# A change to a kernel

A Trainium2 kernel in raw Bass. Each change is traced through the code before it is run; then its result is given, and at the end why.

## The inputs

From the reference program:

~~~python
D_MODEL = 1024
BATCH = 1
SEQ = 512
DEPTH = 1
N_META = 16
ATT_HEADS = 8
ATT_KV_HEADS = 2
ATT_HEAD_DIM = 64
ATT_REP = ATT_HEADS // ATT_KV_HEADS
WINDOW = 128
BLOCK = 128
GLA_HEADS = 4
GLA_DK = 64
GLA_DV = 128
GLA_RANK = 16
GLA_TAU = 16.0
GLA_CHUNK = 64
N_DIR = 2
ATT_WIDTH = ATT_HEADS * ATT_HEAD_DIM
ATT_KV_WIDTH = ATT_KV_HEADS * ATT_HEAD_DIM
GLA_QK_WIDTH = GLA_HEADS * GLA_DK
GLA_WIDTH = GLA_HEADS * GLA_DV
MIX_WIDTH = ATT_WIDTH + GLA_WIDTH
PROJ_WIDTHS = (ATT_WIDTH, ATT_KV_WIDTH, ATT_KV_WIDTH, GLA_QK_WIDTH, GLA_QK_WIDTH, GLA_WIDTH, GLA_WIDTH, N_DIR * GLA_RANK)
IN_WIDTH = sum(PROJ_WIDTHS)
SPLIT_POINTS = tuple(int(v) for v in np.cumsum(PROJ_WIDTHS)[:-1])
D_FF = 2816
LN_EPS = 1e-5
DN_ALPHA = (2.0 * DEPTH) ** 0.25
DN_BETA = (8.0 * DEPTH) ** -0.25
kernel_name = "hymba_swa_gla_macaron_deepnorm_encoder"
_drawn_inputs = setup_inputs
def setup_inputs(seed: int = 0) -> dict:
    key = jax.random.key(seed)
    ks = jax.random.split(key, 24)
    nrm = jax.random.normal
    f32 = jnp.float32
    def gain(k, shape):
        return 1.0 + 0.02 * nrm(k, shape, f32)
    def small(k, shape, s=0.02):
        return s * nrm(k, shape, f32)
    return {
        'x': nrm(ks[0], (BATCH, SEQ, D_MODEL), f32),
        'meta_tokens': nrm(ks[1], (N_META, D_MODEL), f32),
        'ln_in_g': gain(ks[2], (D_MODEL,)),
        'ln_in_b': small(ks[3], (D_MODEL,)),
        'ffn1_ln_g': gain(ks[4], (DEPTH, D_MODEL)),
        'ffn1_ln_b': small(ks[5], (DEPTH, D_MODEL)),
        'ffn1_w_gate': nrm(ks[6], (DEPTH, D_MODEL, D_FF), f32) * D_MODEL ** -0.5,
        'ffn1_w_up': nrm(ks[7], (DEPTH, D_MODEL, D_FF), f32) * D_MODEL ** -0.5,
        'ffn1_w_down': nrm(ks[8], (DEPTH, D_FF, D_MODEL), f32) * (D_FF ** -0.5 * DN_BETA),
        'w_in': nrm(ks[9], (DEPTH, D_MODEL, IN_WIDTH), f32) * D_MODEL ** -0.5,
        'attn_sink': small(ks[10], (DEPTH, ATT_HEADS), 0.5),
        'gla_gate_w2': nrm(ks[11], (DEPTH, N_DIR, GLA_RANK, GLA_QK_WIDTH), f32) * GLA_RANK ** -0.5,
        'gla_gate_b': small(ks[12], (DEPTH, N_DIR, GLA_QK_WIDTH), 0.1),
        'gla_norm_g': gain(ks[13], (DEPTH, GLA_DV)),
        'w_out': nrm(ks[14], (DEPTH, MIX_WIDTH, D_MODEL), f32) * (MIX_WIDTH ** -0.5 * DN_BETA),
        'mix_ln_g': gain(ks[15], (DEPTH, D_MODEL)),
        'mix_ln_b': small(ks[16], (DEPTH, D_MODEL)),
        'ffn2_w_gate': nrm(ks[17], (DEPTH, D_MODEL, D_FF), f32) * D_MODEL ** -0.5,
        'ffn2_w_up': nrm(ks[18], (DEPTH, D_MODEL, D_FF), f32) * D_MODEL ** -0.5,
        'ffn2_w_down': nrm(ks[19], (DEPTH, D_FF, D_MODEL), f32) * (D_FF ** -0.5 * DN_BETA),
        'ffn2_ln_g': gain(ks[20], (DEPTH, D_MODEL)),
        'ffn2_ln_b': small(ks[21], (DEPTH, D_MODEL)),
    }
def setup_inputs(seed=0):
    import zlib
    import numpy as np
    out = dict(_drawn_inputs(seed))
    spreads = {}
    factors = {'attn_sink': 25.626,
     'gla_gate_b': 6.229,
     'gla_norm_g': 23.912,
     'mix_ln_g': 2.828,
     'mix_ln_b': 2.817,
     'ffn2_ln_g': 8.71,
     'ffn2_ln_b': 8.111}
    for name, (base, spread) in spreads.items():
        noise = np.random.default_rng([zlib.crc32(name.encode()), seed]).standard_normal(out[name].shape)
        drawn = base * np.exp(spread * noise) if base else spread * noise
        out[name] = __import__('jax').numpy.asarray(drawn.astype(out[name].dtype))
    for name, factor in factors.items():
        out[name] = (out[name] * factor).astype(out[name].dtype)
    return out
~~~

## The kernel

This version passes the check below. Parts that the changes do not touch are left out, as marked.

~~~python
from contextlib import ExitStack
import numpy as np
import concourse.bass as bass
from concourse import mybir
F32 = mybir.dt.float32
F16 = mybir.dt.float16
I32 = mybir.dt.int32
ALU = mybir.AluOpType
ACT = mybir.ActivationFunctionType
AX = mybir.AxisListType
LARGEST = bass.bass_isa.ReduceOp.max
P = 128
D_MODEL, SEQ, N_META = 1024, 512, 16
T = SEQ + N_META
HALF = T // 2
KD = D_MODEL // P
D_FF = 2816
KF = D_FF // P
HEADS, GROUPS, DH = 8, 2, 64
REP = HEADS // GROUPS
WINDOW = BLOCK = 128
NB = SEQ // BLOCK
G_HEADS, DK, DV, RANK, TAU = 4, 64, 128, 16, 16.0
N_DIR = 2
PAIRS = G_HEADS * DK // P
CH = 88
NCH = T // CH
MID = CH // 2
EPS = 1e-5
ALPHA = 2.0 ** 0.25
NEG = -1e30
EXP_LIMIT = 40.0 * TAU
SINK_COL = N_META
KEYS = T + 1
S_MID = N_META + 1 + 3 * BLOCK
S_END = N_META + 1 + 2 * BLOCK
S_META = N_META + 1 + BLOCK
MROW = 32
C_G = [0, 16, 32, 48]
C_B = [8, 24, 40, 56]
C_NORM = 64
C_GATE = 65
C_SINK = 69
C_SINKM = C_SINK + HEADS
N_PAR = C_SINKM + GROUPS
N_GU, N_DN = KF, KD
IN_COLS = [N_DIR * RANK + 2 * P] + [2 * P] * 8
N_IN, N_OUT = len(IN_COLS), KD // 2
GU = [0, N_GU + N_DN + N_IN + N_OUT]
DN = [GU[0] + N_GU, GU[1] + N_GU]
IN0 = DN[0] + N_DN
OUT0 = IN0 + N_IN
GU_COLS = 2 * KD * P
DN_COLS = KF * P
OUT_COLS = KD * 2 * P
SLOT = DN_COLS
N_CONST = 7
PRODUCTS = ((0, 0), (0, 1), (1, 0))
EXP_MASK = 0x7F800000
EXP_ONE = float(1 << 23)
EXP_TOP = 14
XF_GU, XF_IN, XF_INQ, XF_FOUND = [0, 2], 1, 3, 4
KF_A = KF - 2
HID, HID_B, MIX = [0, 3], [1, 4], 2
N_FOUND = 5
N_XF = XF_FOUND + N_FOUND
SHIFT_TILES = [4, 6, 4, 6]
SHIFT_SUMS = [sum(n - 1 for n in SHIFT_TILES[:L]) for L in range(5)]
HI_BESIDE = [0, 9, 18]
LO_BESIDE = [0, 8, 16]
B_STEPS = 9
def slopes():
    return [2.0 ** (-8.0 * (i + 1) / HEADS) for i in range(HEADS)]
def build(nc, xT, params, rel_mid, rel_first, bias_meta, ident_in, masks_in, reset_in, w2_in,
          gate, up, down, w_in, w_out, out):
    with ExitStack() as ctx:
        def sb(name, shape, dt=F32):
            return ctx.enter_context(nc.sbuf_tensor(name, shape, dt))
        def sem(name):
            return ctx.enter_context(nc.semaphore(name))
        PS = ctx.enter_context(nc.psum_tensor("PS", [P, 8, 512], F32))
        H = sb("H", [P, KD, T])
        X = sb("X", [P, KD, T])
        xs = sb("xs", [P, 2, KD, T], F16)
        stage = sb("stage", [P, 2, SLOT])
# ... lines 86 to 131 left out
        def part(pool, shape):
            buf, start, size = pools[pool]
            n = int(np.prod(shape[1:]))
            pools[pool][1] += n
            assert start + n <= size, (pool, start, n, size)
            ap = buf[0:shape[0], start:start + n]
            if len(shape) == 2:
                return ap
            names = "abcd"[:len(shape) - 1]
            return ap.rearrange(f"p ({' '.join(names)}) -> p {' '.join(names)}",
                                **{n: s for n, s in zip(names, shape[1:])})
# ... lines 143 to 152 left out
        V = part("X", [P, PAIRS, N_DIR, T])
# ... lines 154 to 169 left out
        PT = part("X", [P, GROUPS, 4, REP * BLOCK])
# ... lines 171 to 174 left out
        N_UNIT = 1 + NB * REP
# ... lines 176 to 178 left out
        def score_buf(n):
            return (scores, scores2)[n // 2 % 2].rearrange("p (a t) -> p a t", a=2)[:, n % 2, :]
# ... lines 181 to 225 left out
        res_ready_b = sem("res_ready_b")
# ... lines 227 to 275 left out
        def halves(ap):
            return ap.rearrange("p (h c) -> p h c", h=2)
        def pair(bank, rows=P):
            return PS[0:rows, bank:bank + 2, 0:HALF]
        def w_view(slot, part, kt, cols):
            return wsp[:, slot, part, 0:kt * cols].rearrange("p (k n) -> p k n", k=kt)
        Z = N_DIR * RANK
        TILES = ([("z", 0, 0, 0)] + [("g", i, i // 2, (Z if i < 2 else 0) + P * (i % 2)) for i in range(G_HEADS)]
# ... lines 284 to 286 left out
        LAST_OF = [max(n for n, t in enumerate(TILES) if t[2] == c) for c in range(N_IN)]
        GATES = [(j, d) for j in range(PAIRS) for d in range(N_DIR)]
        GATES_AFTER = {0: [0], 1: [1], 2: [2], 3: [3]}
        DECAYS_AT = {6: 0, 7: 1}
        UNITS = [(-1, 0)] + [(n, j) for n in range(NB) for j in range(REP)]
        def unit_keys(n):
            blocks = [0] if n < 0 else [b for b in (n - 1, n, n + 1) if 0 <= b < NB]
            lo, hi = SINK_COL + 1 + BLOCK * blocks[0], SINK_COL + 1 + BLOCK * (blocks[-1] + 1)
            runs = [(0, hi)] if blocks[0] == 0 else [(0, SINK_COL + 1), (lo, hi)]
            return runs, blocks
        def chunk(ap, c):
            return ap[..., CH * c:CH * (c + 1)]
        def unit_cols(u):
            return sum(hi - lo for lo, hi in unit_keys(UNITS[u][0])[0])
        def gate_col(q):
            j, d = GATES[q]
            return PAIRS * d + j
        x_sum, sq_sum = std, rstd
        delta, delta_sq = tmp_a[:, 0, :], tmp_a[:, 1, :]
        def add_tile(vector, engine, L, n):
            if n > 1:
                engine.wait_ge(x_summed, SHIFT_SUMS[L] + n - 1)
            vector.tensor_tensor(x_sum[:, :], X[:, 0, :] if n == 1 else x_sum[:, :], X[:, n, :], ALU.add).then_inc(x_summed, 1)
        block = ctx.enter_context(nc.Block())
        @block.sync
        def _(sp):
            def load_gu(f, m, slot):
                sp.dma_start(stage[:, slot, 0:KD * P], gate[f][m]).then_inc(w_loaded[slot], 16)
                sp.dma_start(stage[:, slot, KD * P:GU_COLS], up[f][m]).then_inc(w_loaded[slot], 16)
            def load_halves(src, slot, cols):
                h = cols // 2
                sp.dma_start(stage[:, slot, 0:h], src[:, 0:h]).then_inc(w_loaded[slot], 16)
                sp.dma_start(stage[:, slot, h:cols], src[:, h:cols]).then_inc(w_loaded[slot], 16)
# ... lines 320 to 322 left out
            for f in range(2):
                for m in range(2):
                    if f:
                        sp.wait_ge(w_ready, GU[f] + m - 1)
                    load_gu(f, m, (GU[f] + m) % 2)
                with sp.Fori(0, (N_GU - 2) // 2) as i:
                    for t in range(2):
                        sp.wait_ge(w_ready, GU[f] + 1 + t + 2 * i)
                        load_gu(f, 2 * i + 2 + t, (GU[f] + t) % 2)
                with sp.Fori(0, N_DN // 2) as i:
                    for t in range(2):
                        sp.wait_ge(w_ready, DN[f] - 1 + t + 2 * i)
                        load_halves(down[f][2 * i + t], (DN[f] + t) % 2, DN_COLS)
                if f == 0:
# ... lines 337 to 347 left out
        def _(pe):
            def shift_mean(L):
                pe.wait_ge(x_summed, SHIFT_SUMS[L + 1])
                for h in range(2):
                    mm = nc.tensor.matmul(PS[:, 6 + h, 0:HALF], ones[:, :], x_sum[:, h * HALF:(h + 1) * HALF], start=True, stop=True)
                mm.then_inc(mean_ready, 1)
# ... lines 354 to 371 left out
            def squares(L, src, first):
                if first:
                    pe.wait_ge(sq_summed, (KD - 2) * (L + 1))
                for h in range(2):
                    mm = nc.tensor.matmul(PS[:, 4 + h, 0:HALF], ones[:, :], src[:, h * HALF:(h + 1) * HALF],
                                          start=first, stop=not first)
                return mm
            def gu_tile(c, slot, m, s, f, first=False):
                pe.wait_ge(w_ready, c + 1)
                pe.wait_ge(hid_done, KF * f + m + 1)
                for g, k in [(g, k) for k in range(KD) for g in range(2)] if first else [(g, k) for g in range(2) for k in range(KD)]:
                    if first and g == 0:
                        pe.wait_ge(x_ready, 2 * KD * f + k + 1)
                    for wp, xp in PRODUCTS:
                        w = wsp[:, slot, wp, (g * KD + k) * P:(g * KD + k + 1) * P]
                        for h in range(2):
                            mm = nc.tensor.matmul(PS[:, 4 * s + 2 * g + h, 0:HALF], w, xs[:, xp, k, h * HALF:(h + 1) * HALF],
                                                  start=k == 0 and wp + xp == 0, stop=k == KD - 1 and wp == 1)
                mm.then_inc(gu_ready, 1)
            def res_tile(r, s, w, src, kt, k_sem=None, k0=0, norm=None, split_at=None, before_b=None):
                pe.wait_ge(res_done, r + 1)
                for k in range(kt):
# ... lines 394 to 402 left out
                    for wp, xp in PRODUCTS:
                        for h in range(2):
                            mm = nc.tensor.matmul(PS[:, 4 * b + 2 * s + h, 0:HALF], w(wp, k), src(xp, k)[:, h * HALF:(h + 1) * HALF],
                                                  start=k in (0, split_at) and wp + xp == 0,
                                                  stop=k + 1 in (kt, split_at) and wp == 1)
                mm.then_inc(res_ready if split_at is None else res_ready_b, 1)
            def ffn(f):
                for m in range(2):
# ... lines 411 to 414 left out
                def down_tile(c, slot, r, s, first=False, norm=None, before_b=None):
                    pe.wait_ge(w_ready, c + 1)
                    res_tile(r, s, lambda p, k: wsp[:, slot, p, k * P:(k + 1) * P], lambda p, k: hid_s[:, k, p, :], KF,
                             hs_ready if first else None, KF * f, norm, KF_A, before_b)
# ... lines 419 to 425 left out
                L = 2 * f + 1
# ... lines 427 to 449 left out
                def products(dst, cols, lhs_is_x, h=None):
                    for k in range(KD):
                        for wp, xp in PRODUCTS:
                            w = w_view(ci % 2, wp, KD, IN_COLS[c])[:, k, col:col + cols[0]]
                            x = xs[:, xp, k, cols[1]:cols[2]]
                            mm = nc.tensor.matmul(dst, x if lhs_is_x else w, w if lhs_is_x else x,
                                                  start=k == 0 and wp + xp == 0, stop=k == KD - 1 and wp == 1)
                    return mm
# ... lines 458 to 470 left out
            def gates(q):
                j, d = GATES[q]
                if q == 0:
                    pe.wait_ge(const_loaded, 16 * N_CONST)
                    pe.wait_ge(proj_done, 2 + 1)
                if q >= 2:
                    pe.wait_ge(gate_abs, q - 1)
                    pe.wait_ge(gate_min, q - 1)
                for h in range(2):
                    mm = nc.tensor.matmul(PS[:, 4 + 2 * (q % 2) + h, 0:HALF], w2[:, d, j * P:(j + 1) * P],
                                          zT[:, h * HALF:(h + 1) * HALF], start=True, stop=True)
                mm.then_inc(gate_ready, 1)
# ... lines 483 to 547 left out
            def gla_norm():
                for h in range(G_HEADS):
                    pe.wait_ge(o_sq, h + 1)
                    if h == 0:
                        pe.wait_ge(kx_done, PAIRS * NCH // 2)
                        pe.wait_ge(st_done, 2 * PAIRS * (NCH - 1))
                    if h >= 2:
                        pe.wait_ge(o_std, h - 1)
                    for x in range(2):
                        mm = nc.tensor.matmul(PS[:, 4 + 2 * (h % 2) + x, 0:HALF], ones_dv[:, :],
                                              tmp_a[:, h % 2, x * HALF:(x + 1) * HALF], start=True, stop=True)
                    mm.then_inc(o_ssum, 1)
# ... lines 560 to 594 left out
            def att_values(n):
# ... lines 596 to 602 left out
                for g in range(GROUPS):
                    dst = PS[DH * g:DH * (g + 1), 6 + (n + 1) % 2, 0:cols]
                    c = slice(DH * g, DH * (g + 1))
                    nc.tensor.matmul(dst, av[0:N_META, 0, c], PT[0:N_META, g, 0, 0:cols], start=True, stop=False)
                    for i, b in enumerate(blocks):
                        mm = nc.tensor.matmul(dst, av[:, 1 + b, c], PT[:, g, i + 1, 0:cols],
                                              start=False, stop=i == len(blocks) - 1)
# ... lines 610 to 628 left out
            for u in range(len(UNITS)):
                att_transposes(u)
                if u + 2 < len(UNITS):
                    att_scores(u + 2)
                if u == 0 or UNITS[u][1] == REP - 1:
                    att_values(UNITS[u][0])
            for n in range(KD):
# ... lines 636 to 643 left out
        def _(act):
# ... lines 645 to 652 left out
            def square(L, k):
                if L and k >= SHIFT_TILES[L]:
                    act.wait_ge(res_done, 2 + KD * (L - 1) + k + 1)
                else:
                    act.wait_ge(centred, KD * L + k + 1)
                if k >= 2:
                    act.wait_ge(sq_summed, (KD - 2) * L + max(1, k - 2))
                nc.scalar.activation(tmp_b[:, k % 2, :], X[:, k, :], ACT.Square).then_inc(squared, 1)
            def layer_norm(L):
# ... lines 662 to 670 left out
                for k in range(KD):
# ... lines 672 to 674 left out
                    if L < 3:
                        if L == 0 and k == 0:
                            act.wait_ge(b_step, B_STEPS)
                        nc.scalar.activation(xs[:, 0, k, :], X[:, k, :], ACT.Identity, scale=par_s[:, C_G[L] + k:C_G[L] + k + 1],
                                             bias=par_s[:, C_B[L] + k:C_B[L] + k + 1]).then_inc(x_hi, 1)
            def split_hi(c, slot, cols):
                act.wait_ge(w_scale, 4 * c + 3)
                nc.scalar.activation(wsp[:, slot, 0, 0:cols], stage[:, slot, 0:cols], ACT.Copy,
                                     scale=wscale[:, slot:slot + 1]).then_inc(w_hi, 1)
            def silu_tile(c, slot, m, s, f):
                act.wait_ge(gu_ready, KF * f + m + 1)
                act.wait_ge(out_scale, c + 1)
                nc.scalar.activation(halves(tmp_a[:, s, :]), pair(4 * s), ACT.Silu,
                                     scale=oscale[:, slot:slot + 1]).then_inc(silu_ready, 1)
            def ffn(f):
                with act.Fori(0, (N_GU - 2) // 2) as i:
                    for t in range(2):
                        c, slot = GU[f] + t + 2 * i, (GU[f] + t) % 2
                        split_hi(c + 1, 1 - slot, GU_COLS)
                        silu_tile(c, slot, 2 * i + t, t, f)
                def hidden_hi(first, last):
                    for m in range(first, last):
                        i = HID[f] if m < KF_A else HID_B[f]
                        if m in (0, KF_A):
                            act.wait_ge(h_step, 4 * i + 3)
                            act.wait_ge(hid_done, 2 + KF * f + (KF_A if m == 0 else KF))
                        if m >= 2:
                            act.wait_ge(hs_ready, KF * f + m - 1)
                        nc.scalar.activation(hid_s[:, m, 0, :], hid[:, m + 2, :], ACT.Copy,
                                             scale=hscale[:, i:i + 1]).then_inc(hs_hi, 1)
                for n, m in enumerate((KF_A, KF_A + 1)):
                    c = GU[f] + m
                    split_hi(c + 1, (c + 1) % 2, GU_COLS if m < KF - 1 else DN_COLS)
                    hidden_hi(HI_BESIDE[n], HI_BESIDE[n + 1])
                    silu_tile(c, c % 2, m, m % 2, f)
                hidden_hi(HI_BESIDE[2], KF)
                L = 2 * f + 1
                for q in range(N_DN):
                    c = DN[f] + q + 1
                    if q < N_DN - 1 or f == 0:
                        if q:
                            act.wait_ge(res_ready_b, KD * f + q)
                        split_hi(c, c % 2, DN_COLS if q < N_DN - 1 else KD * IN_COLS[0])
                    if q >= SHIFT_TILES[L]:
                        for k in range(0 if q == SHIFT_TILES[L] else q, q + 1):
                            square(L, k)
            def proj_out(n):
                kind, i, c, _ = TILES[n]
                bank = 2 * (n % 2)
                slot = (IN0 + c) % 2
                back = oscale[:, slot:slot + 1]
                def out(dst, src, func=ACT.Copy):
                    return nc.scalar.activation(dst, src, func, scale=back[0:src.shape[0]])
                act.wait_ge(proj_ready, n + 1)
                act.wait_ge(out_scale, IN0 + c + 1)
                if kind == "z":
                    last = out(halves(zT), pair(bank, Z))
# ... lines 732 to 745 left out
            def gates(q):
                act.wait_ge(gate_ready, q + 1)
                if q >= 2:
                    act.wait_ge(log_gate, q - 1)
                ln = tmp_a[:, q % 2, :]
                nc.scalar.activation(halves(ln), pair(4 + 2 * (q % 2)), ACT.Abs,
                                     bias=par[:, C_GATE + gate_col(q):C_GATE + gate_col(q) + 1]).then_inc(gate_abs, 1)
                act.wait_ge(gate_abs, q + 1)
                nc.scalar.activation(ln, ln, ACT.Exp, scale=-1.0).then_inc(gate_exp, 1)
                act.wait_ge(gate_exp, q + 1)
                nc.scalar.activation(ln, ln, ACT.Ln, bias=1.0).then_inc(gate_ln, 1)
# ... lines 757 to 772 left out
            def gla(j):
                for cc in range(NCH // 2):
                    n = j * (NCH // 2) + cc
                    act.wait_ge(kx_ready, n + 1)
                    nc.scalar.activation(kxT[:, 2 * cc:2 * cc + 2, :],
                                         PS[0:CH, 4 + n % 2, :].rearrange("p (s n) -> p s n", s=2), ACT.Copy).then_inc(kx_done, 1)
                for c in range(NCH):
                    n = j * NCH + c
                    act.wait_ge(o_ready, n + 1)
                    nc.scalar.activation(chunk(gO[:, 2 * j:2 * j + 2, :], c),
                                         PS[:, 4 + 2 * (n % 2):6 + 2 * (n % 2), 0:CH],
                                         ACT.Copy).then_inc(o_done, 1)
            def gla_norm():
                act.wait_ge(o_done, PAIRS * NCH)
                for h in range(G_HEADS):
                    if h >= 2:
                        act.wait_ge(o_ssum, h - 1)
                        act.wait_ge(o_rstd, h - 1)
                    nc.scalar.activation(tmp_a[:, h % 2, :], gO[:, h, :], ACT.Square).then_inc(o_sq, 1)
                    act.wait_ge(o_ssum, h + 1)
                    nc.scalar.activation(halves(tmp_b[:, h % 2, :]), pair(4 + 2 * (h % 2)), ACT.Sqrt,
                                         bias=eps[:, 0:1]).then_inc(o_std, 1)
            def att_exp(u):
                cols = unit_cols(u)
                for g in range(GROUPS):
                    i = 2 * u + g
                    act.wait_ge(s_max, i + 1)
                    p = score_buf(i)[:, 0:cols]
                    nc.scalar.activation(p, p, ACT.Exp, scale=-1.0, bias=smin[:, i:i + 1],
                                         accum_out=ssum[:, i:i + 1]).then_inc(p_exp, 1)
            def att_copy(u):
                n, j = UNITS[u]
                k = len(unit_keys(n)[1]) + 1
                act.wait_ge(pt_ready, 2 * u + 1)
                if n < 0:
                    act.wait_ge(o_final, G_HEADS)
                if n >= 0:
                    act.wait_ge(att_ready, n + 1)
                nc.scalar.activation(PT[:, 0, 0:k, j * P:(j + 1) * P],
                                     PS[:, 4, 0:k * P].rearrange("p (k n) -> p k n", n=P), ACT.Copy).then_inc(pt_act, 1)
            for k in range(KD):
                square(0, k)
                if k == 3:
                    split_hi(0, 0, GU_COLS)
            layer_norm(0)
            ffn(0)
            layer_norm(1)
            for n in range(len(TILES)):
                if n == 0 or n - 1 in LAST_OF:
                    c = IN0 + TILES[n][2] + 1
                    split_hi(c, c % 2, KD * 2 * P)
                    for q in GATES_AFTER.get(TILES[n][2] - 1, []):
                        gates(q)
# ... lines 826 to 841 left out
            for n in range(N_OUT):
                c = OUT0 + n + 1
                if n:
                    act.wait_ge(res_ready, KD + 2 * n)
                split_hi(c, c % 2, OUT_COLS if n < N_OUT - 1 else GU_COLS)
                if 2 * n >= SHIFT_TILES[2]:
                    for k in range(0 if 2 * n == SHIFT_TILES[2] else 2 * n, 2 * n + 2):
# ... lines 849 to 853 left out
        def _(dve):
            def centre(L):
                dve.wait_ge(mean_ready, L + 1)
                for k in range(KD):
                    x = halves((X if L == 0 or k < SHIFT_TILES[L] else H)[:, k, :])
                    nc.vector.scalar_tensor_tensor(x, pair(6), -float(KD) / SHIFT_TILES[L], x, ALU.mult, ALU.add).then_inc(centred, 1)
            def layer_norm(L):
# ... lines 861 to 867 left out
                def split_lo(k):
                    dve.wait_ge(x_hi, KD * L + k + 1)
                    nc.vector.scalar_tensor_tensor(xs[:, 1, k, :], H[:, k, :], xscale[:, L:L + 1], xs[:, 0, k, :],
                                                   ALU.mult, ALU.subtract).then_inc(x_ready, 1)
                for k in range(KD):
# ... lines 873 to 876 left out
                    nc.vector.tensor_tensor(X[:, k, :], X[:, k, :], rstd[:, :], ALU.mult).then_inc(normed, 1)
                    if k >= 2 and L < 3:
                        split_lo(k - 2)
                if L < 3:
                    split_lo(KD - 2)
                    split_lo(KD - 1)
            def scale_of(largest, e, neg, scale, inv, signal, at):
                nc.vector.tensor_scalar(e, largest.bitcast(I32), EXP_MASK, None, ALU.bitwise_and).then_inc(signal, 1)
                dve.wait_ge(signal, at + 1)
                nc.vector.tensor_scalar(neg, e, (EXP_TOP + 1) * EXP_ONE, -1.0, ALU.max, ALU.mult).then_inc(signal, 1)
                dve.wait_ge(signal, at + 2)
                nc.vector.tensor_scalar(scale.bitcast(I32), neg, (2 * 127 + EXP_TOP) * EXP_ONE, None, ALU.add).then_inc(signal, 1)
                nc.vector.tensor_scalar(inv.bitcast(I32), neg, -1.0, -EXP_TOP * EXP_ONE, ALU.mult, ALU.add).then_inc(signal, 1)
            def hidden_max(m):
                nc.vector.tensor_reduce(hmax[:, :].unsqueeze(2)[:, m, :], hid[:, m + 2, :], AX.X, ALU.max,
                                        apply_absolute_value=True).then_inc(h_max, 1)
            def chunk_max(c, slot, half_c, cols, tile=None, tile_at=0):
                one = slice(slot, slot + 1)
                if tile is not None:
                    dve.wait_ge(hid_done, 2 + tile_at + tile + 1)
                dve.wait_ge(w_loaded[slot], 32 * half_c + 32)
                nc.vector.tensor_reduce(cmax[:, one], stage[:, slot, 0:cols], AX.X, ALU.max,
                                        apply_absolute_value=True).then_inc(w_max, 1)
                if tile is not None:
                    hidden_max(tile)
            def split(c, slot, cols, xf=None, used=None):
                one = slice(slot, slot + 1)
                dve.wait_ge(w_all, c + 1)
                scale_of(call[:, one], cexp[:, one], cneg[:, one], wscale[:, one], winv[:, one], w_scale, 4 * c)
                if used is not None:
                    dve.wait_ge(proj_done, used)
                if xf is not None:
                    out_scale_of(c, slot, xf)
                dve.wait_ge(w_hi, c + 1)
                nc.vector.scalar_tensor_tensor(wsp[:, slot, 1, 0:cols], stage[:, slot, 0:cols], wscale[:, one],
                                               wsp[:, slot, 0, 0:cols], ALU.mult, ALU.subtract).then_inc(w_ready, 1)
            def out_scale_of(c, slot, xf):
                dve.wait_ge(w_scale, 4 * c + 4)
                nc.vector.tensor_tensor(oscale[:, slot:slot + 1], winv[:, slot:slot + 1], xinv[:, xf:xf + 1],
                                        ALU.mult).then_inc(out_scale, 1)
            def hidden_tile(m, slot, s, f):
                dve.wait_ge(silu_ready, KF * f + m + 1)
                nc.vector.scalar_tensor_tensor(halves(hid[:, m + 2, :]), pair(4 * s + 2), oscale[:, slot:slot + 1],
                                               halves(tmp_a[:, s, :]), ALU.mult, ALU.mult).then_inc(hid_done, 1)
            def residual_tile(n, s, r, slot, r_b=None):
                dve.wait_ge(res_ready, r + 1)
                sum_a = nc.vector.scalar_tensor_tensor(halves(X[:, n, :]), pair(2 * s), oscale[:, slot:slot + 1], halves(H[:, n, :]),
                                                       ALU.mult, ALU.add)
                if r_b is None:
                    sum_a.then_inc(res_done, 1)
                else:
                    sum_a.then_inc(res_a, 1)
                    dve.wait_ge(res_a, r_b + 1)
                    dve.wait_ge(res_ready_b, r_b + 1)
                    nc.vector.scalar_tensor_tensor(halves(X[:, n, :]), pair(4 + 2 * s), oscale_b[:, slot:slot + 1],
                                                   halves(X[:, n, :]), ALU.mult, ALU.add).then_inc(res_done, 1)
            def back_scale(i, share):
                one = slice(i, i + 1)
                dve.wait_ge(h_all, i + 1)
                scale_of(hall[:, one], hexp[:, one], hneg[:, one], hscale[:, one], hinv[:, one], h_step, 4 * i)
                dve.wait_ge(h_step, 4 * i + 4)
                nc.vector.tensor_scalar(xinv[:, XF_FOUND + i:XF_FOUND + i + 1], hinv[:, one], share, None, ALU.mult).then_inc(xf_done, 1)
            def ffn(f):
                def step(m):
                    c = GU[f] + m
                    last = m == KF - 1
                    cols = DN_COLS if last else GU_COLS
                    if m:
                        chunk_max(c + 1, (c + 1) % 2, (c + 1) // 2, cols, m - 1, KF * f)
                    split(c + 1, (c + 1) % 2, cols, None if last else XF_GU[f])
                    hidden_tile(m, c % 2, m % 2, f)
                def largest_hidden(i, first, last, reductions):
                    dve.wait_ge(h_max, (KF + 2) * f + last + reductions)
                    nc.vector.tensor_reduce(hm[:, i:i + 1], hmax[:, first:last], AX.X, ALU.max).then_inc(h_max, 1)
                def hidden_lo(first, last):
                    for m in range(first, last):
                        i = HID[f] if m < KF_A else HID_B[f]
                        dve.wait_ge(hs_hi, KF * f + m + 1)
                        nc.vector.scalar_tensor_tensor(hid_s[:, m, 1, :], hid[:, m + 2, :], hscale[:, i:i + 1], hid_s[:, m, 0, :],
                                                       ALU.mult, ALU.subtract).then_inc(hs_ready, 1)
                step(0)
                step(1)
                with dve.Fori(0, (N_GU - 4) // 2) as i:
                    for t in range(2):
                        m, c, slot = 2 + t + 2 * i, GU[f] + 2 + t + 2 * i, (GU[f] + t) % 2
                        chunk_max(c + 1, 1 - slot, (GU[f] + t + 3) // 2 + i, GU_COLS, m - 1, KF * f)
                        split(c + 1, 1 - slot, GU_COLS, XF_GU[f])
                        hidden_tile(m, slot, t, f)
                for n, m in enumerate((KF_A, KF_A + 1)):
                    c = GU[f] + m
                    cols = GU_COLS if n == 0 else DN_COLS
                    chunk_max(c + 1, (c + 1) % 2, (c + 1) // 2, cols, m - 1, KF * f)
                    if n == 0:
                        largest_hidden(HID[f], 0, KF_A, 0)
                    split(c + 1, (c + 1) % 2, cols, XF_GU[f] if n == 0 else None)
                    if n == 0:
                        back_scale(HID[f], 0.5 / ALPHA)
                    hidden_lo(LO_BESIDE[n], LO_BESIDE[n + 1])
                    hidden_tile(m, c % 2, m % 2, f)
                dve.wait_ge(hid_done, 2 + KF * (f + 1))
                hidden_max(KF - 1)
                largest_hidden(HID_B[f], KF_A, KF, 1)
                hidden_lo(LO_BESIDE[2], KF_A)
                back_scale(HID_B[f], 0.5 / ALPHA)
                hidden_lo(KF_A, KF)
                dve.wait_ge(xf_done, HID_B[f] + 1)
                for q in range(N_DN):
                    c = DN[f] + q
                    out_scale_of(c, c % 2, XF_FOUND + HID[f])
                    nc.vector.tensor_tensor(oscale_b[:, c % 2:c % 2 + 1], winv[:, c % 2:c % 2 + 1],
                                            xinv[:, XF_FOUND + HID_B[f]:XF_FOUND + HID_B[f] + 1],
                                            ALU.mult).then_inc(out_scale_b, 1)
                    if q < N_DN - 1 or f == 0:
                        cols, xf = (DN_COLS, None) if q < N_DN - 1 else (KD * IN_COLS[0], XF_IN)
                        chunk_max(c + 1, (c + 1) % 2, (c + 1) // 2, cols)
                        split(c + 1, (c + 1) % 2, cols, xf)
                    if q == SHIFT_TILES[2 * f + 1]:
                        centre(2 * f + 1)
                        dve.wait_ge(centred, KD * (2 * f + 2))
                    dve.wait_ge(out_scale, c + 1)
                    dve.wait_ge(out_scale_b, KD * f + q + 1)
                    residual_tile(q, q % 2, 2 * KD * f + q, c % 2, KD * f + q)
            def gates(q):
                j, d = GATES[q]
                v = V[:, j, d, :]
                lg = tmp_b[:, q % 2, :]
                dve.wait_ge(gate_abs, q + 1)
                nc.vector.tensor_scalar(halves(lg), pair(4 + 2 * (q % 2)), par[:, C_GATE + gate_col(q):C_GATE + gate_col(q) + 1],
# ... lines 1005 to 1030 left out
            def decayed(j, d):
                    q = N_DIR * j + d
                    dve.wait_ge(dec_exp, 4 * q + 1)
                    nc.vector.tensor_tensor(q_in[:, d, :], q_in[:, d, :], gqT[:, j, :], ALU.mult).then_inc(dec_dve, 1)
                    dve.wait_ge(dec_exp, 4 * q + 2)
                    nc.vector.tensor_tensor(k_in[:, d, :], k_in[:, d, :], gkT[:, j, :], ALU.mult).then_inc(dec_dve, 1)
# ... lines 1037 to 1068 left out
            def gla_norm():
                dve.wait_ge(o_done, PAIRS * NCH)
                for h in range(G_HEADS):
                    r = (std, rstd)[h % 2]
                    nc.vector.scalar_tensor_tensor(tmp_g[:, h % 2, :], gO[:, h, :], par[:, C_NORM:C_NORM + 1], sg[:, h, :],
                                                   ALU.mult, ALU.mult).then_inc(o_gated, 1)
                    dve.wait_ge(o_std, h + 1)
                    nc.vector.reciprocal(r[:, :], tmp_b[:, h % 2, :]).then_inc(o_rstd, 1)
                    dve.wait_ge(o_rstd, h + 1)
                    dve.wait_ge(o_gated, h + 1)
                    nc.vector.tensor_tensor(gO[:, h, :], tmp_g[:, h % 2, :], r[:, :], ALU.mult).then_inc(o_final, 1)
# ... lines 1080 to 1098 left out
            def att_recip(u):
                for g in range(GROUPS):
                    i = 2 * u + g
                    dve.wait_ge(p_exp, i + 1)
                    nc.vector.reciprocal(srec[:, i:i + 1], ssum[:, i:i + 1]).then_inc(p_rec, 1)
                if u >= 2:
                    dve.wait_ge(pt_ready, 2 * (u - 1))
                for g in range(GROUPS):
                    i = 2 * u + g
                    dve.wait_ge(p_rec, i + 1)
                    nc.vector.tensor_scalar(diag[:, u % 2, g, :], ident[:, :], srec[:, i:i + 1], None, ALU.mult).then_inc(diag_done, 1)
            def att_copy(u):
                n, j = UNITS[u]
                k = len(unit_keys(n)[1]) + 1
                dve.wait_ge(pt_ready, 2 * u + 2)
                if n >= 0:
                    dve.wait_ge(att_ready, n + 1)
                nc.vector.tensor_copy(PT[:, 1, 0:k, j * P:(j + 1) * P],
                                      PS[:, 5, 0:k * P].rearrange("p (k n) -> p k n", n=P)).then_inc(pt_dve, 1)
            def att_out(n):
                    dve.wait_ge(att_ready, n + 2)
                    o = PS[:, 6 + (n + 1) % 2, :]
                    if n < 0:
                        nc.vector.tensor_copy(mix[:, 0:REP, 0:N_META],
                                              o[:, 0:P].rearrange("p (r m) -> p r m", r=REP)[:, :, 0:N_META]).then_inc(att_done, 1)
                    else:
                        nc.vector.tensor_copy(mix[:, 0:REP, N_META + n * BLOCK:N_META + (n + 1) * BLOCK],
                                              o.rearrange("p (r m) -> p r m", r=REP)).then_inc(att_done, 1)
# ... lines 1127 to 1148 left out
            centre(0)
            chunk_max(0, 0, 0, GU_COLS)
            split(0, 0, GU_COLS, XF_GU[0])
            chunk_max(1, 1, 0, GU_COLS)
            layer_norm(0)
            ffn(0)
            chunk_max(IN0 + 1, (IN0 + 1) % 2, (IN0 + 1) // 2, KD * 2 * P)
            layer_norm(1)
            for i in range(N_IN):
                c = IN0 + i + 1
                if i:
                    chunk_max(c, c % 2, c // 2, KD * 2 * P)
                d = DECAYS_AT.get(i)
                if d is not None:
                    exponents(0, d)
                xf = None if i == N_IN - 1 else XF_INQ if i + 1 in (2, 6, 7) else XF_IN
                split(c, c % 2, KD * 2 * P, xf, 2 + LAST_OF[i - 1] + 1 if i else None)
                for q in GATES_AFTER.get(i - 1, []):
                    gates(q)
# ... lines 1168 to 1182 left out
            for u in range(len(UNITS)):
# ... lines 1184 to 1186 left out
                if u + 2 < len(UNITS):
                    att_max(u + 2)
                if u == 0 or UNITS[u][1] == REP - 1:
                    att_out(UNITS[u][0])
            dve.wait_ge(att_done, NB + 1)
# ... lines 1192 to 1194 left out
            nc.vector.tensor_reduce(hm[:, MIX:MIX + 1], mmax[:, :], AX.X, ALU.max).then_inc(m_max, 1)
            back_scale(MIX, 1.0 / ALPHA)
            for k in range(KD):
                dve.wait_ge(m_hi, k + 1)
# ... lines 1199 to 1201 left out
            for n in range(N_OUT):
                c = OUT0 + n
                out_scale_of(c, c % 2, XF_FOUND + MIX)
                last = n == N_OUT - 1
                cols = GU_COLS if last else OUT_COLS
                chunk_max(c + 1, (c + 1) % 2, (c + 1) // 2, cols)
                split(c + 1, (c + 1) % 2, cols, XF_GU[1] if last else None)
                if 2 * n == SHIFT_TILES[2]:
                    centre(2)
                    dve.wait_ge(centred, KD * 3)
                dve.wait_ge(out_scale, c + 1)
                for t in range(2):
                    residual_tile(2 * n + t, t, KD + 2 * n + t, c % 2)
            chunk_max(GU[1] + 1, (GU[1] + 1) % 2, (GU[1] + 1) // 2, GU_COLS)
            layer_norm(2)
            ffn(1)
            layer_norm(3)
        @block.gpsimd
        def _(pool):
            nc.gpsimd.memset(ones[:, :], 1.0 / D_MODEL).then_inc(ready0, 1)
            nc.gpsimd.memset(ones_dv[:, :], 1.0 / DV).then_inc(ready0, 1)
            nc.gpsimd.memset(eps[:, 0:1], EPS).then_inc(ready0, 1)
            nc.gpsimd.memset(eps[:, 1:2], EPS / ALPHA ** 2).then_inc(ready0, 1)
            nc.gpsimd.memset(kT[:, SINK_COL:SINK_COL + 1], 0.0).then_inc(ready0, 1)
            for n, s in enumerate((hid_done, hid_done, res_done, res_done, proj_done, proj_done)):
                nc.gpsimd.memset(credit[:, n:n + 1], 0.0).then_inc(s, 1)
            def over_all(c, slot):
                pool.wait_ge(w_max, c + 1)
                nc.gpsimd.partition_all_reduce(call[:, slot:slot + 1], cmax[:, slot:slot + 1], P, LARGEST).then_inc(w_all, 1)
            def add_squares(L, first, last):
                for n in range(first, last + 1):
                    pool.wait_ge(squared, KD * L + n + 1)
                    if n > 1:
                        pool.wait_ge(sq_summed, (KD - 2) * L + n - 1)
                    nc.gpsimd.tensor_tensor(sq_sum[:, :], tmp_b[:, 0, :] if n == 1 else sq_sum[:, :], tmp_b[:, n % 2, :],
                                            ALU.add).then_inc(sq_summed, 1)
            def add_tiles(L, first, last):
                for n in range(first, last + 1):
                    pool.wait_ge(res_done, 2 + KD * (L - 1) + n + 1)
                    add_tile(nc.gpsimd, pool, L, n)
            def shift_tiles(L):
                pool.wait_ge(delta_out, 2 * L + 1)
                for k in range(1, KD):
                    nc.gpsimd.tensor_tensor(X[:, k, :], X[:, k, :], delta, ALU.subtract).then_inc(shifted, 1)
            def hidden_chunks(f):
                for c in range(GU[f] + 2, DN[f] + 1):
                    over_all(c, c % 2)
                    if c == GU[f] + KF_A + 1:
                        pool.wait_ge(h_max, (KF + 2) * f + KF_A + 1)
                        over_all_h(HID[f])
                pool.wait_ge(h_max, (KF + 2) * (f + 1))
                over_all_h(HID_B[f])
            def down_chunks(f):
                L = 2 * f + 1
                for q in range(N_DN):
                    c = DN[f] + q + 1
                    if q < N_DN - 1 or f == 0:
                        over_all(c, c % 2)
                    if q == 1:
                        add_tiles(L, 1, 1)
                    elif 1 < q < SHIFT_TILES[L]:
                        add_tiles(L, q, q)
                    elif q >= SHIFT_TILES[L]:
                        if q < KD - 1:
                            add_squares(L, 1 if q == SHIFT_TILES[L] else q, q)
                if f == 0:
                    over_all(IN0 + 1, (IN0 + 1) % 2)
                shift_tiles(L)
            def over_all_h(i):
                nc.gpsimd.partition_all_reduce(hall[:, i:i + 1], hm[:, i:i + 1], P, LARGEST).then_inc(h_all, 1)
            pool.wait_ge(b_max, 1)
            nc.gpsimd.partition_all_reduce(ball[:, :], bmax[:, :], P, LARGEST).then_inc(b_all, 1)
# ... lines 1274 to 1282 left out
            def decays(j, dirs=range(N_DIR)):
                for d in dirs:
                    q = N_DIR * j + d
                    pool.wait_ge(dec_exp, 4 * q + 3)
                    nc.gpsimd.tensor_tensor(q_ex[:, d, :], q_ex[:, d, :], gqT[:, j, :], ALU.mult).then_inc(dec_pool, 1)
                    pool.wait_ge(dec_exp, 4 * q + 4)
                    nc.gpsimd.tensor_tensor(k_ex[:, d, :], k_ex[:, d, :], gkT[:, j, :], ALU.mult).then_inc(dec_pool, 1)
# ... lines 1290 to 1296 left out
            for src, dst in ((rel[:, S_MID:S_MID + S_END], bias_first), (rel[:, 0:S_MID], bias_mid)):
                for h, slope in enumerate(slopes()):
                    nc.gpsimd.tensor_scalar(dst[:, h, :], src, slope, None, ALU.mult).then_inc(rel_done, 1)
                pool.wait_ge(rel_done, HEADS if dst is bias_first else 2 * HEADS)
# ... lines 1301 to 1303 left out
            for n in range(N_OUT):
# ... lines 1305 to 1307 left out
                else:
                    add_squares(2, 1 if 2 * n == SHIFT_TILES[2] else 2 * n, min(2 * n + 1, KD - 2))
            over_all(GU[1] + 1, (GU[1] + 1) % 2)
            shift_tiles(2)
            hidden_chunks(1)
# ... lines 1313 to 1334 left out
def lay_out(x, meta_tokens, ln_in_g, ln_in_b, ffn1_ln_g, ffn1_ln_b, ffn1_w_gate, ffn1_w_up, ffn1_w_down,
            w_in, attn_sink, gla_gate_w2, gla_gate_b, gla_norm_g, w_out, mix_ln_g, mix_ln_b,
            ffn2_w_gate, ffn2_w_up, ffn2_w_down, ffn2_ln_g, ffn2_ln_b):
    def kcols(w):
        return w.reshape(-1, P, w.shape[1]).transpose(1, 0, 2)
    def chunks(w, cols):
        k = kcols(w)
        n = w.shape[1] // cols
        return k.reshape(P, -1, n, cols).transpose(2, 0, 1, 3).reshape(n, P, -1)
    tokens = np.concatenate([meta_tokens, x[0]], 0)
    arrays = {"xT": kcols(tokens.T).reshape(P, -1)}
    cols = [v.reshape(KD, P).T for v in (ln_in_g, ln_in_b, ffn1_ln_g, ffn1_ln_b, mix_ln_g, mix_ln_b, ffn2_ln_g, ffn2_ln_b)]
# ... lines 1347 to 1354 left out
    arrays["w2"] = w2
    for f, (g, u, dn) in enumerate([(ffn1_w_gate, ffn1_w_up, ffn1_w_down), (ffn2_w_gate, ffn2_w_up, ffn2_w_down)]):
        arrays[f"gate{f}"] = chunks(g[0], P)
        arrays[f"up{f}"] = chunks(u[0], P)
# ... lines 1359 to 1371 left out
def kernel(**inputs):
# ... lines 1373 to 1378 left out
    ap = {k: nc.dram_tensor(f"in_{k}", v.shape, F32, kind="ExternalInput").ap() for k, v in arrays.items()}
    out = nc.dram_tensor("out_T", (KD, P, SEQ), F32, kind="ExternalOutput").ap()
# ... lines 1381 to 1387 left out
~~~

## The check

Each version is built for the chip and then run in the instruction-level simulator with its race detector on. The run must end, and the outputs must be finite and agree with the reference within bounds. A version can fail by a data race, a semaphore race, a deadlock, NaN or inf, wrong values, a read of memory that it has not written, or a refusal by the build. The simulator fills memory that was never written with NaN and refuses most reads of bytes that still belong to an earlier tile.

## Change 1, to the kernel above

~~~diff
--- before.py
+++ after.py
@@ -66,8 +66,8 @@
 N_XF = XF_FOUND + N_FOUND
 SHIFT_TILES = [4, 6, 4, 6]
 SHIFT_SUMS = [sum(n - 1 for n in SHIFT_TILES[:L]) for L in range(5)]
-HI_BESIDE = [0, 9, 18]
-LO_BESIDE = [0, 8, 16]
+HI_STEPS = [0, 3, 9, KF_A]
+LO_STEPS = [0, 3, 5, 13]
 B_STEPS = 9
 def slopes():
     return [2.0 ** (-8.0 * (i + 1) / HEADS) for i in range(HEADS)]
@@ -702,18 +702,21 @@
                             act.wait_ge(hs_ready, KF * f + m - 1)
                         nc.scalar.activation(hid_s[:, m, 0, :], hid[:, m + 2, :], ACT.Copy,
                                              scale=hscale[:, i:i + 1]).then_inc(hs_hi, 1)
-                for n, m in enumerate((KF_A, KF_A + 1)):
-                    c = GU[f] + m
-                    split_hi(c + 1, (c + 1) % 2, GU_COLS if m < KF - 1 else DN_COLS)
-                    hidden_hi(HI_BESIDE[n], HI_BESIDE[n + 1])
-                    silu_tile(c, c % 2, m, m % 2, f)
-                hidden_hi(HI_BESIDE[2], KF)
+                c = GU[f] + KF_A
+                split_hi(c + 1, (c + 1) % 2, GU_COLS)
+                hidden_hi(HI_STEPS[0], HI_STEPS[1])
+                silu_tile(c, c % 2, KF_A, 0, f)
+                split_hi(c + 2, c % 2, DN_COLS)
+                hidden_hi(HI_STEPS[1], HI_STEPS[2])
+                silu_tile(c + 1, (c + 1) % 2, KF_A + 1, 1, f)
+                hidden_hi(HI_STEPS[2], HI_STEPS[3])
+                split_hi(c + 3, (c + 1) % 2, DN_COLS)
+                hidden_hi(KF_A, KF)
                 L = 2 * f + 1
                 for q in range(N_DN):
                     c = DN[f] + q + 1
-                    if q < N_DN - 1 or f == 0:
-                        if q:
-                            act.wait_ge(res_ready_b, KD * f + q)
+                    if 0 < q < N_DN - 1 or q and f == 0:
+                        act.wait_ge(res_ready_b, KD * f + q)
                         split_hi(c, c % 2, DN_COLS if q < N_DN - 1 else KD * IN_COLS[0])
                     if q >= SHIFT_TILES[L]:
                         for k in range(0 if q == SHIFT_TILES[L] else q, q + 1):
@@ -900,6 +903,9 @@
                 if tile is not None:
                     hidden_max(tile)
             def split(c, slot, cols, xf=None, used=None):
+                chunk_scale(c, slot, xf, used)
+                chunk_lo(c, slot, cols)
+            def chunk_scale(c, slot, xf=None, used=None):
                 one = slice(slot, slot + 1)
                 dve.wait_ge(w_all, c + 1)
                 scale_of(call[:, one], cexp[:, one], cneg[:, one], wscale[:, one], winv[:, one], w_scale, 4 * c)
@@ -907,6 +913,8 @@
                     dve.wait_ge(proj_done, used)
                 if xf is not None:
                     out_scale_of(c, slot, xf)
+            def chunk_lo(c, slot, cols):
+                one = slice(slot, slot + 1)
                 dve.wait_ge(w_hi, c + 1)
                 nc.vector.scalar_tensor_tensor(wsp[:, slot, 1, 0:cols], stage[:, slot, 0:cols], wscale[:, one],
                                                wsp[:, slot, 0, 0:cols], ALU.mult, ALU.subtract).then_inc(w_ready, 1)
@@ -962,23 +970,30 @@
                         chunk_max(c + 1, 1 - slot, (GU[f] + t + 3) // 2 + i, GU_COLS, m - 1, KF * f)
                         split(c + 1, 1 - slot, GU_COLS, XF_GU[f])
                         hidden_tile(m, slot, t, f)
-                for n, m in enumerate((KF_A, KF_A + 1)):
-                    c = GU[f] + m
-                    cols = GU_COLS if n == 0 else DN_COLS
-                    chunk_max(c + 1, (c + 1) % 2, (c + 1) // 2, cols, m - 1, KF * f)
-                    if n == 0:
-                        largest_hidden(HID[f], 0, KF_A, 0)
-                    split(c + 1, (c + 1) % 2, cols, XF_GU[f] if n == 0 else None)
-                    if n == 0:
-                        back_scale(HID[f], 0.5 / ALPHA)
-                    hidden_lo(LO_BESIDE[n], LO_BESIDE[n + 1])
-                    hidden_tile(m, c % 2, m % 2, f)
+                c, f0 = GU[f] + KF_A, KF * f
+                slot, other = c % 2, (c + 1) % 2
+                chunk_max(c + 1, other, (c + 1) // 2, GU_COLS, KF_A - 1, f0)
+                largest_hidden(HID[f], 0, KF_A, 0)
+                chunk_scale(c + 1, other, XF_GU[f])
+                back_scale(HID[f], 0.5 / ALPHA)
+                chunk_lo(c + 1, other, GU_COLS)
+                chunk_max(c + 2, slot, (c + 2) // 2, DN_COLS)
+                hidden_tile(KF_A, slot, 0, f)
+                chunk_scale(c + 2, slot)
+                hidden_lo(LO_STEPS[0], LO_STEPS[1])
+                chunk_lo(c + 2, slot, DN_COLS)
+                hidden_lo(LO_STEPS[1], LO_STEPS[2])
+                chunk_max(c + 3, other, (c + 3) // 2, DN_COLS, KF_A, f0)
+                hidden_tile(KF_A + 1, other, 1, f)
+                chunk_scale(c + 3, other)
+                hidden_lo(LO_STEPS[2], LO_STEPS[3])
                 dve.wait_ge(hid_done, 2 + KF * (f + 1))
                 hidden_max(KF - 1)
                 largest_hidden(HID_B[f], KF_A, KF, 1)
-                hidden_lo(LO_BESIDE[2], KF_A)
+                hidden_lo(LO_STEPS[3], KF_A)
                 back_scale(HID_B[f], 0.5 / ALPHA)
                 hidden_lo(KF_A, KF)
+                chunk_lo(c + 3, other, DN_COLS)
                 dve.wait_ge(xf_done, HID_B[f] + 1)
                 for q in range(N_DN):
                     c = DN[f] + q
@@ -986,7 +1001,7 @@
                     nc.vector.tensor_tensor(oscale_b[:, c % 2:c % 2 + 1], winv[:, c % 2:c % 2 + 1],
                                             xinv[:, XF_FOUND + HID_B[f]:XF_FOUND + HID_B[f] + 1],
                                             ALU.mult).then_inc(out_scale_b, 1)
-                    if q < N_DN - 1 or f == 0:
+                    if 0 < q < N_DN - 1 or q and f == 0:
                         cols, xf = (DN_COLS, None) if q < N_DN - 1 else (KD * IN_COLS[0], XF_IN)
                         chunk_max(c + 1, (c + 1) % 2, (c + 1) // 2, cols)
                         split(c + 1, (c + 1) % 2, cols, xf)
@@ -1244,7 +1259,7 @@
                 for k in range(1, KD):
                     nc.gpsimd.tensor_tensor(X[:, k, :], X[:, k, :], delta, ALU.subtract).then_inc(shifted, 1)
             def hidden_chunks(f):
-                for c in range(GU[f] + 2, DN[f] + 1):
+                for c in range(GU[f] + 2, DN[f] + 2):
                     over_all(c, c % 2)
                     if c == GU[f] + KF_A + 1:
                         pool.wait_ge(h_max, (KF + 2) * f + KF_A + 1)
@@ -1255,7 +1270,7 @@
                 L = 2 * f + 1
                 for q in range(N_DN):
                     c = DN[f] + q + 1
-                    if q < N_DN - 1 or f == 0:
+                    if 0 < q < N_DN - 1 or q and f == 0:
                         over_all(c, c % 2)
                     if q == 1:
                         add_tiles(L, 1, 1)
~~~

### Trace

1. The diff, hunk by hunk.
 - Constants: `HI_BESIDE`/`LO_BESIDE` become `HI_STEPS = [0, 3, 9, KF_A]` and `LO_STEPS = [0, 3, 5, 13]`.
 - ACT `ffn`: the two-trip loop is unrolled, with hidden tiles 0-2, 3-8 and 9-19, then chunk c+3, then 20-21. It touches `wsp` part 0, `hid_s` part 0, `tmp_a`, `w_hi`, `hs_hi` and `silu_ready`. The down loop skips the split at q = 0.
 - DVE `split` is cut into `chunk_scale` and `chunk_lo`.
 - DVE `ffn`: the tail is rescheduled. It touches `cmax`, `wscale`, `wsp` part 1, `hmax`, `hid_s` part 1, `w_max`, `w_scale`, `w_ready`, `hs_ready` and `hid_done`.
 - DVE down loop: q = 0 no longer prepares a chunk.
 - Pool `hidden_chunks` takes one more chunk (`DN[f] + 2` as range end), and `down_chunks` skips q = 0.

2. Numbers. KF = 22, KF_A = 20, KD = N_DN = 8, N_IN = 9 and N_OUT = 4, so GU = [0, 43] and DN = [22, 65]. For f = 0, c = 20, slot = 0 and other = 1. Chunks 21, 22 and 23 use slots 1, 0 and 1. For f = 1, c = 63 and chunks 64, 65 and 66 use slots 0, 1 and 0. `IN_COLS`, `HID[0] = 0` and `HID_B[0] = 1` are unchanged.

3. Does the split of `split` lose a wait? `split` calls `chunk_scale` and then `chunk_lo`, in the old order: `w_all`, `scale_of`, optional `proj_done`, optional `out_scale_of`, `w_hi`, then the low part. `one` is defined again in `chunk_lo`. All other callers behave as before, so this closes.

4. Chunk counts on Pool. `range(2, 24)` for f = 0 covers chunks 2 to 23. `down_chunks` then takes q = 1..7, that is chunks 24 to 30, and chunk 31 follows. No chunk is missed or doubled. For f = 1, `range(45, 67)` ends with 66, and q = 1..6 gives 67 to 72. ACT and DVE use the same condition: `0 < q < N_DN - 1 or q and f == 0` parses as (0 < q < 7) or (q and f == 0), which is false at q = 0. The counts agree.

5. Does chunk 23's early high part overwrite weights still in use? ACT runs `silu_tile(c + 1, ..., KF_A + 1, 1, f)` before `split_hi(c + 3, ...)`. That silu waits for `gu_ready` 22, and PE has then finished chunk 21 in slot 1. Likewise `silu_tile(c, ...)` waits for `gu_ready` 21 before chunk 22 overwrites slot 0. At q = 1, chunk 24 waits for `res_ready_b` 1, after PE's first down tile, which read chunk 22. The slot reuse closes.

6. Is `stage` ready for `chunk_max(c + 2, slot, (c + 2) // 2, DN_COLS)`? It waits for `w_loaded[0]` at 32 * 11 + 32 = 384. Chunk 22 is slot 0's twelfth chunk, and 12 * 32 = 384. Sync issues that load after `w_ready` ≥ `DN[0] - 1` = 21, which is chunk 20's low part. Chunk 23 needs `w_ready` ≥ 22, given by `chunk_lo(c + 1, ...)`. Both loads can arrive, so this is not a block.

7. Does Pool reach `over_all_h(HID[0])`? It handles chunk 21 and then waits for `h_max` 21. `chunk_max(21, ..., KF_A - 1, f0)` ends with `hidden_max(19)`, making 20, and `largest_hidden(0, 0, 20, 0)` waits for 20 and makes 21. `back_scale(0, ...)` then finds `h_all` ≥ 1 and raises `h_step` to 4. DVE continues to `chunk_lo(21)`, whose `w_hi` 22 comes from `split_hi(21)`, the first tail instruction of ACT. That waits for `w_scale` 87, which `chunk_scale(21)` gives. So far both engines advance.

8. Now ACT's next call, `hidden_hi(HI_STEPS[0], HI_STEPS[1])` = `hidden_hi(0, 3)`. At m = 0 it waits for `h_step` 3 and `hid_done` 2 + 20 = 22, both met after hidden tile 19 and the two credits. m = 0 and m = 1 need no `hs_ready`. At m = 2 the code says `if m >= 2: act.wait_ge(hs_ready, KF * f + m - 1)`, a wait for `hs_ready` ≥ 1. Who provides that one? The printed increment is in DVE's `hidden_lo`: `.then_inc(hs_ready, 1)`. The credit loop raises only `hid_done`, `res_done` and `proj_done`.

9. Where is the first `hidden_lo` on DVE? The order after `chunk_lo(21)` is `chunk_max(c + 2, slot, ...)`, `hidden_tile(KF_A, slot, 0, f)`, `chunk_scale(c + 2, slot)`, `hidden_lo(LO_STEPS[0], LO_STEPS[1])`. `hidden_tile` begins with `dve.wait_ge(silu_ready, KF * f + m + 1)`, that is 21. `silu_ready` stands at 20 after tile 19, and number 21 is ACT's `silu_tile(c, c % 2, KF_A, 0, f)`, issued after `hidden_hi(0, 3)`.

10. Could either engine pass its wait by issuing later work? The Trainium skill's PSUM page states that the ScalarE and VectorE queues are strict FIFO, so ACT cannot reach the silu past the wait at m = 2, and DVE cannot reach `hidden_lo` past `hidden_tile`. ACT waits for `hs_ready` 1 from DVE, and DVE waits for `silu_ready` 21 from ACT. That is a cycle, independent of timing.

11. Check against the old schedule, to see whether the reading of these waits is sound. There ACT ran `hidden_hi(0, 9)` before silu 20, needing `hs_ready` 7 at m = 8. DVE ran `hidden_lo(0, 8)` before `hidden_tile(20)`, and `hidden_lo` at m = 0 needs only `hs_hi` 1. The two interleaved and finished. The new order puts the low parts behind the hidden tile, which removes precisely that supply.

12. The second stage has the same shape. `hidden_hi(3, 9)` at m = 8 needs `hs_ready` 7 before silu 21. DVE has done only `hidden_lo(0, 3)` and `(3, 5)`, giving 5, before `hidden_tile(KF_A + 1, other, 1, f)` waits for `silu_ready` 22. At m = 7, `hs_ready` 6 is already out of reach. This cycle would remain even if the first were absent.

13. Remaining places. `hidden_max(20)` moves to `chunk_max(c + 3, ..., KF_A, f0)`, which waits for `hid_done` 23, so `h_max` would reach 22, then 23 and 24, matching `largest_hidden(HID_B[f], KF_A, KF, 1)`. `cmax[:, 0]` is rewritten for chunk 22 only after DVE waited for `w_all` 21, so Pool's read of it had ended. `out_scale_of(22)` still comes in the down loop in order. Parts of ACT `layer_norm` and of PE `ffn` and `res_tile` are left out, but the printed waits form the cycle by themselves.

14. Weighing. No race appears in the printed lines before the stall. The first fault met is in the first FFN: ACT stands at m = 2 on `hs_ready` ≥ 1 and DVE at hidden tile 20 on `silu_ready` ≥ 21, on every schedule. Step 12's cycle ranks second. The forecast is a deadlock.

Verdict before the run: it deadlocks (chance of passing: 2 in 100).

### Result

The version deadlocked.

~~~text
DeadlockException: Deadlock detected!
simulate(): machine quiescent with 28 timeline(s) still parked — deadlock:
  core 0 I-5074: parked on SemWait { wait: SyncWait { sync_type: semaphore, id: 139, ant_name: Some("hs_ready"), wait_mode: sem_ge_imm, wait_value: Some(1), wait_reg: None }, receive_overhead_ns: 8 }
  core 0 I-6017: parked on SemWait { wait: SyncWait { sync_type: semaphore, id: 123, ant_name: Some("silu_ready"), wait_mode: sem_ge_imm, wait_value: Some(21), wait_reg: None }, receive_overhead_ns: 7 }
  core 0 I-696: parked on SemWait { wait: SyncWait { sync_type: semaphore, id: 145, ant_name: Some("hid_done"), wait_mode: sem_ge_imm, wait_value: Some(23), wait_reg: None }, receive_overhead_ns: 12 }
[cut]
~~~

## Trying a fix

Steps 8 to 10 found the cycle: the message's hs_ready 1 is ACT's wait at m = 2, silu_ready 21 is DVE's at hidden tile 20. Step 12 found its twin. With lows 0 then 5 available, HI_STEPS bounds must be at most 2 and 7.

~~~diff
--- before.py
+++ after.py
@@ -67,5 +67,5 @@
 SHIFT_TILES = [4, 6, 4, 6]
 SHIFT_SUMS = [sum(n - 1 for n in SHIFT_TILES[:L]) for L in range(5)]
-HI_STEPS = [0, 3, 9, KF_A]
+HI_STEPS = [0, 2, 7, KF_A]
 LO_STEPS = [0, 3, 5, 13]
 B_STEPS = 9
~~~

High parts 0 and 1 need no hs_ready, so silu 20 is reached. High part 6 needs hs_ready 5, which hidden_lo(3, 5) supplies before tile 21. Every low part before tile 21 needs hs_hi 5 at most, and seven high parts precede silu 21. The waits and increment totals stay as they are. The remaining risk is a race in the early preparation of chunk 23, which the stall hid; the left-out PE lines cannot be checked, but the printed order looks sound. Chance of passing: 90 in 100.

The patched version passed the check.

The pass confirms that bounds 2 and 7 cure both waits; the simulator also found no race in chunk 23's early preparation, and the patched version was not run on a chip. It adds no wait and keeps the new schedule, giving up one high part before silu 20 and two of the nine before silu 21. DVE was the other place: `hidden_lo(0, 1)` before hidden tile 20 and `LO_STEPS[2]` = 7. Neither bound was tested alone.

## Why change 1 failed

The rule is from the code's semaphore counts plus the Trainium skill's statement that the ScalarE and VectorE queues are strict FIFO: high part m may run before a silu only if DVE issues at least m - 1 low parts before the hidden tile that waits for that silu. The earlier kernel kept this by running `hidden_lo(0, 8)` before `hidden_tile(20)`. A chip would hang as well (not run).

The trace in hindsight. Steps 8 to 10 decided it, and they hold. The second cycle in step 12 was never reached, so no run shows it; by the code it is real in the failing version, since m = 7 needs 6 and m = 8 needs 7 against a supply of 5. The patched version lacks it, because its second stage ends at m = 6. The pass also settles the simulator's view of the doubts in steps 4 to 6 and 13 about chunk counts, slot reuse and `h_max`, though not a chip's. Step 13 left parts of PE `ffn` and `res_tile` open, and the verdict did not rest on them.

To carry over. When interleaved work on two in-order engines is rescheduled, check at each cross-engine handoff that the highest count one engine waits for before its own signal is no more than what the other has issued before waiting for that signal, plus any increments from elsewhere, such as credits.
